# A change to a kernel

A Trainium2 kernel in Tile. Each change is traced through the code before it is run; then its result is given, and at the end why.

## The inputs

From the reference program:

~~~python
D_MODEL = 1024
BATCH = 1
SEQ = 256
DEPTH = 4
DEC_BATCH = 8
DEC_SEQ = 1
PAST_LEN = 2048
PAGE_SIZE = 128
N_MIXERS = 3
N_A = (DEPTH + 2) // 3
N_B = (DEPTH + 1) // 3
N_C = DEPTH // 3
CONV_A_W = 3
POOL_WINDOWS = (2, 4, 8, 16)
N_POOL_GROUPS = len(POOL_WINDOWS)
POOL_GROUP = D_MODEL // N_POOL_GROUPS
POOL_HIST = max(POOL_WINDOWS) - 1
CONV_C_W = 31
C_INNER = D_MODEL
MLP_HIDDEN = 4 * D_MODEL
EPS = 1e-6
kernel_name = "hybrid_conv_pool_conformer_decoder_step"
_first_inputs = setup_inputs
_narrow_inputs = setup_inputs
~~~

The reference program's inputs, by name, type and shape:

~~~text
x_prompt: float32 [1, 256, 1024]
x_sample: float32 [8, 1, 1024]
state_conv_a: float32 [2, 8, 2, 1024]
state_pool: float32 [1, 8, 15, 1024]
state_conv_c: float32 [1, 8, 30, 1024]
norm_mix_g: float32 [4, 1024]
norm_mlp_g: float32 [4, 1024]
norm_final_g: float32 [1024]
a_w_in: float32 [2, 1024, 3072]
a_conv_w: float32 [2, 3, 1024]
a_w_out: float32 [2, 1024, 1024]
b_w_group: float32 [1, 4, 256, 256]
b_scale: float32 [1, 1024]
c_w_pw1: float32 [1, 1024, 2048]
c_b_pw1: float32 [1, 2048]
c_conv_w: float32 [1, 31, 1024]
c_conv_b: float32 [1, 1024]
c_ln_g: float32 [1, 1024]
c_ln_b: float32 [1, 1024]
c_w_pw2: float32 [1, 1024, 1024]
c_b_pw2: float32 [1, 1024]
mlp_w1: float32 [4, 1024, 4096]
mlp_w2: float32 [4, 4096, 1024]
~~~

## The kernel

This version passes the check below.

~~~python
from contextlib import ExitStack
import concourse.bass as bass
import concourse.tile as tile
from concourse import mybir
from concourse._compat import with_exitstack
from concourse.masks import make_identity
F32 = mybir.dt.float32
F32R = mybir.dt.float32r
AF = mybir.ActivationFunctionType
ALU = mybir.AluOpType
D = 1024
NB = D // 128
SEQ = 256
DB = 8
T = SEQ + DB
EPS = 1e-6
HID = 4096
RING = 5
STAGE = 3
@with_exitstack
def decoder_trunk(ctx: ExitStack, tc: tile.TileContext, i, o):
    nc = tc.nc
    P = 128
    const = ctx.enter_context(tc.tile_pool(name="const", bufs=1))
    wst = ctx.enter_context(tc.tile_pool(name="wst", bufs=STAGE))
    wsp = ctx.enter_context(tc.tile_pool(name="wsp", bufs=RING))
    act = ctx.enter_context(tc.tile_pool(name="act", bufs=1))
    tmp = ctx.enter_context(tc.tile_pool(name="tmp", bufs=2))
    io = ctx.enter_context(tc.tile_pool(name="io", bufs=2))
    pmm = ctx.enter_context(tc.tile_pool(name="pmm", bufs=6, space=bass.MemoryType.PSUM))
    pst = ctx.enter_context(tc.tile_pool(name="pst", bufs=1, space=bass.MemoryType.PSUM))
    ptp = ctx.enter_context(tc.tile_pool(name="ptp", bufs=1, space=bass.MemoryType.PSUM))
    ctx.enter_context(tc.manual_schedule())
    ident = const.tile([P, P], F32, name="ident")
    ones = const.tile([P, P], F32, name="ones")
    scratch = const.tile([P, 1], F32, name="scratch")
    def unit(w, r0, c0):
        return w[r0:r0 + 1024, c0:c0 + 256].rearrange("(k p) c -> p k c", p=P)
    units = []
    def mixer_units(layer):
        kind = layer % 3
        if kind == 0:
            w, wo = i["a_w_in"][layer // 3], i["a_w_out"][layer // 3]
            for j in range(4):
                for part in (1, 2, 0):
                    units.append(unit(w, 0, part * D + j * 256))
            for j in range(4):
                units.append(unit(wo, 0, j * 256))
        elif kind == 1:
            units.append(i["b_w_group"][0].rearrange("g (k p) e -> p (g k) e", p=P))
        else:
            for j in range(4):
                for part in (1, 0):
                    units.append(unit(i["c_w_pw1"][0], 0, part * D + j * 256))
            for j in range(4):
                units.append(unit(i["c_w_pw2"][0], 0, j * 256))
    def mlp_units(layer):
        for h in range(2):
            for j in range(8):
                units.append(unit(i["mlp_w1"][layer], 0, h * 2048 + j * 256))
            for j in range(4):
                for g in range(2):
                    units.append(unit(i["mlp_w2"][layer], h * 2048 + g * 1024, j * 256))
    for layer in range(4):
        mixer_units(layer)
        mlp_units(layer)
    staged = {}
    split = {}
    background = []
    nxt_load = [0]
    nxt_split = [0]
    taken = [0]
    lo_engine = [nc.vector]
    def load_to(n):
        while nxt_load[0] < min(n, len(units)):
            u = nxt_load[0]
            t = wst.tile([P, 8, 256], F32, tag="wst", name="wst")
            if u == 0:
                nc.sync.dma_start(out=t[:, 0:4], in_=units[u][:, 0:4])
                load_xin(1)
                nc.sync.dma_start(out=t[:, 4:8], in_=units[u][:, 4:8])
            else:
                nc.sync.dma_start(out=t, in_=units[u])
            staged[u] = t
            nxt_load[0] += 1
    def split_to(n):
        while nxt_split[0] < min(n, len(units)):
            u = nxt_split[0]
            nxt_split[0] += 1
            background.extend((u, k) for k in range(0, 8, 2))
    def piece(u, k):
        if k == 0:
            load_to(u + STAGE)
            split[u] = (
                wsp.tile([P, 8, 256], F32R, tag="whi", name="whi"),
                wsp.tile([P, 8, 256], F32R, tag="wlo", name="wlo"),
            )
        st, (hi, lo) = staged[u], split[u]
        nc.scalar.copy(hi[:, k:k + 2], st[:, k:k + 2])
        (nc.gpsimd if u in (2, 3) else lo_engine[0]).tensor_tensor(
            out=lo[:, k:k + 2], in0=st[:, k:k + 2], in1=hi[:, k:k + 2].bitcast(F32), op=ALU.subtract
        )
        if k == 6:
            staged.pop(u)
    def pump(n, more=True):
        n += min(n, max(0, len(background) - 4)) * more
        for _ in range(min(n, len(background))):
            piece(*background.pop(0))
    def next_unit(begun=False):
        u = taken[0]
        taken[0] += 1
        while background and background[0][0] <= u and not begun:
            piece(*background.pop(0))
        split.pop(u - 1, None)
        return split[u]
    def done_units():
        split_to(taken[0] + RING)
    tails = []
    def tick():
        while tails:
            tails.pop(0)()
    later = []
    lag = [0]
    def run_later(n):
        for _ in range(min(n, len(later))):
            later.pop(0)()
    def mm(ps, w, c, k, xh, xl, n, first, last):
        hi, lo = w
        s = slice(c * P, (c + 1) * P)
        nc.tensor.matmul(ps[:, :n], hi[:, k, s], xh[:, :n], start=first, stop=False)
        nc.tensor.matmul(ps[:, :n], hi[:, k, s], xl[:, :n], start=False, stop=False)
        nc.tensor.matmul(ps[:, :n], lo[:, k, s], xh[:, :n], start=False, stop=last)
    def psum():
        return pmm.tile([P, 512], F32, tag="mm", name="mm")
    nc.gpsimd.memset(ones, 1.0)
    make_identity(nc, ident)
    xin = wsp.tile([P, 2, D], F32, tag="whi", name="xin")
    early = wsp.tile([P, 2, D], F32, tag="wlo", name="early")
    xs, sta = early[:DB, 0], early[:32, 1]
    vrows = io.tile([P, 5, P], F32, tag="io", name="vrows")
    pv = const.tile([P, 424], F32, name="pv")
    def load_xin(h):
        s = slice(h * 512, (h + 1) * 512)
        nc.sync.dma_start(out=xin[:, :, s], in_=i["x_prompt"][0, :, s].rearrange("(b p) d -> p b d", p=P))
    def load_vec(slot, r0, v):
        nc.sync.dma_start(out=vrows[r0:r0 + v.shape[0], slot, :], in_=v)
    def rows(ap):
        return ap.rearrange("l (k p) -> (l k) p", p=P)
    load_xin(0)
    nc.sync.dma_start(out=vrows[0:32, 0, :], in_=rows(i["norm_mix_g"]))
    nc.sync.dma_start(out=xs, in_=i["x_sample"].rearrange("b l d -> (b l) d"))
    load_to(2)
    cw = i["c_conv_w"][0].rearrange("t (k p) -> (t k) p", p=P)
    load_vec(1, 0, i["a_conv_w"].rearrange("l t (k p) -> (l t k) p", p=P))
    load_vec(1, 48, rows(i["norm_mlp_g"]))
    load_vec(1, 80, i["norm_final_g"].rearrange("(k p) -> k p", p=P))
    load_vec(1, 88, rows(i["b_scale"]))
    for r0, name in ((0, "c_b_pw1"), (16, "c_conv_b"), (24, "c_ln_g"), (32, "c_ln_b"), (40, "c_b_pw2")):
        load_vec(2, r0, rows(i[name]))
    load_vec(3, 0, cw[0:128])
    load_vec(4, 0, cw[128:248])
    nc.sync.dma_start(out=sta, in_=i["state_conv_a"].rearrange("l b t d -> (l b t) d"))
    V0 = {"mix": 0, "acw": 32, "mlp": 80, "fin": 112, "bsc": 120, "bpw1": 128, "cb": 144, "lng": 152, "lnb": 160,
          "bpw2": 168, "ccw": 176}
    def col(name, k):
        c = V0[name] + k
        return pv[:, c:c + 1]
    def vectors(slots):
        for slot, n, c0 in slots:
            ps = psum()
            nc.tensor.transpose(ps[:, 0:n], vrows[0:n, slot, :], ident[:n, :n])
            nc.vector.tensor_copy(out=pv[:, c0:c0 + n], in_=ps[:, 0:n])
    xall = act.tile([P, NB, T], F32, name="xall")
    x = [xall[:, k, :] for k in range(NB)]
    xh = [act.tile([P, T + DB], F32R, name=f"xh{k}") for k in range(NB)]
    xl = [act.tile([P, T + DB], F32R, name=f"xl{k}") for k in range(NB)]
    acc = act.tile([P, T], F32, name="acc")
    r = act.tile([P, T], F32, name="r")
    r2 = act.tile([P, T], F32, name="r2")
    def split_x(src, g, h, l):
        if g is None:
            nc.scalar.copy(h, src)
            tails.append(
                lambda: nc.vector.tensor_tensor(out=l, in0=src, in1=h.bitcast(F32), op=ALU.subtract)
            )
        else:
            nc.scalar.activation(h, src, AF.Copy, scale=g)
            tails.append(
                lambda: nc.vector.scalar_tensor_tensor(
                    out=l, in0=src, scalar=g, in1=h.bitcast(F32), op0=ALU.mult, op1=ALU.subtract
                )
            )
    def add_square(k):
        if k == 0:
            nc.scalar.activation(acc, x[k], AF.Square)
        else:
            sq = tmp.tile([P, T], F32, tag="sq", name="sq")
            nc.scalar.activation(sq, x[k], AF.Square)
            nc.gpsimd.tensor_tensor(out=acc, in0=acc, in1=sq, op=ALU.add)
    def x_ready(k, g):
        split_x(x[k], g(k), xh[k][:, :T], xl[k][:, :T])
        add_square(k)
    def rsqrt(v, s, out):
        nc.scalar.activation(s, v, AF.Sqrt)
        nc.vector.reciprocal(out, s)
        nc.vector.tensor_tensor(out=s, in0=out, in1=out, op=ALU.mult)
        nc.vector.scalar_tensor_tensor(out=s, in0=s, scalar=-0.5, in1=v, op0=ALU.mult, op1=ALU.mult)
        nc.vector.scalar_tensor_tensor(out=out, in0=s, scalar=1.5, in1=out, op0=ALU.add, op1=ALU.mult)
    def mean(out, sums):
        nc.vector.tensor_scalar(out=out, in0=sums, scalar1=1.0 / D, scalar2=EPS, op0=ALU.mult, op1=ALU.add)
    def root_table():
        nc.scalar.activation(scratch, ones[:, 0:1], AF.Sqrt)
    def root_tiles(n):
        return (
            tmp.tile([P, n], F32, tag="rv", name="rv", bufs=1),
            tmp.tile([P, n], F32, tag="rs", name="rs", bufs=1),
        )
    def stat_chain():
        ss = pst.tile([P, T], F32, tag="st", name="st")
        nc.tensor.matmul(ss, ones, acc, start=True, stop=True)
        v, s = root_tiles(T)
        mean(v, ss)
        rsqrt(v, s, r)
    def opening_unit(uh, ul, parts=None):
        w = next_unit(parts is not None)
        pss = [psum(), psum()]
        for k in range(NB):
            if parts:
                parts(k)
            elif k == NB - 1:
                tick()
            for c in range(2):
                mm(pss[c], w, c, k, uh[k], ul[k], T, k == 0, k == NB - 1)
        done_units()
        return pss
    def behind(evac, c, ps, flush=False, splits=2):
        if len(later) > lag[0]:
            run_later(1)
        rest = evac(c, ps)
        if flush:
            rest()
            tick()
            pump(splits, False)
        else:
            pump(splits)
            tick()
            rest()
    def blocks(uh, ul, evac, flush=False):
        w = next_unit()
        for c in range(2):
            ps = psum()
            for k in range(NB):
                mm(ps, w, c, k, uh[k], ul[k], T, k == 0, k == NB - 1)
            if c == 1:
                done_units()
            behind(evac, c, ps, flush and c == 1)
    def ahead(uh, ul, between):
        w = next_unit()
        pss = [psum(), psum()]
        for c in range(2):
            for k in range(NB):
                mm(pss[c], w, c, k, uh[k], ul[k], T, k == 0, k == NB - 1)
            if c == 0:
                between()
        done_units()
        return pss
    def opened(pss, evac):
        for c in range(2):
            behind(evac, c, pss[c])
    def wave(n, uh, ul, before, pss=None):
        ws = [next_unit() for _ in range(n)]
        pss = pss or [psum() for _ in range(2 * n)]
        for k in range(NB):
            before(k)
            for lows in (False, True):
                for j, ps in enumerate(pss):
                    (hi, lo), s = ws[j // 2], slice(j % 2 * P, (j % 2 + 1) * P)
                    if lows:
                        nc.tensor.matmul(ps[:, :T], hi[:, k, s], ul[k][:, :T], start=False, stop=k == NB - 1)
                    else:
                        nc.tensor.matmul(ps[:, :T], hi[:, k, s], uh[k][:, :T], start=k == 0, stop=False)
                        nc.tensor.matmul(ps[:, :T], lo[:, k, s], uh[k][:, :T], start=False, stop=False)
        done_units()
        return pss
    def load_x(k):
        ps = psum()
        s = slice(k * P, (k + 1) * P)
        nc.tensor.transpose(ps[:, 0:128], xin[:, 0, s], ident)
        nc.tensor.transpose(ps[:, 128:256], xin[:, 1, s], ident)
        nc.tensor.transpose(ps[:, 256:264], xs[:, s], ident[:DB, :DB])
        nc.vector.tensor_copy(out=x[k], in_=ps[:, :T])
        tick()
        g = col("mix", k)
        nc.scalar.activation(xh[k][:, :T], ps[:, :T], AF.Copy, scale=g)
        tails.append(
            lambda: nc.vector.scalar_tensor_tensor(
                out=xl[k][:, :T], in0=x[k], scalar=g, in1=xh[k][:, :T].bitcast(F32), op0=ALU.mult, op1=ALU.subtract
            )
        )
    apre = [const.tile([P, NB, DB], F32, name=f"apre{l}") for l in range(2)]
    cpre = const.tile([P, NB, DB], F32, name="cpre")
    held = {}
    def prepare_a():
        st = sta
        ps = psum()
        for k in range(NB):
            nc.tensor.transpose(ps[:, k * 32:(k + 1) * 32], st[:, k * P:(k + 1) * P], ident[:32, :32])
        sa = tmp.tile([P, NB, 2, DB, 2], F32, tag="sa", name="sa", bufs=1)
        nc.vector.tensor_copy(out=sa.rearrange("p k l b t -> p (k l b t)"), in_=ps[:, :256])
        for l in range(2):
            part = tmp.tile([P, NB, DB], F32, tag="sp", name="sp", bufs=1)
            for t, dst in ((0, part), (1, apre[l])):
                c0 = V0["acw"] + (l * 3 + t) * 8
                wt = pv[:, c0:c0 + 8].rearrange("p (k o) -> p k o", o=1).to_broadcast([P, NB, DB])
                nc.gpsimd.tensor_tensor(out=dst, in0=sa[:, :, l, :, t], in1=wt, op=ALU.mult)
            nc.gpsimd.tensor_tensor(out=apre[l], in0=apre[l], in1=part, op=ALU.add)
    def selector(name, n, skip, width):
        t = const.tile([n * width, n], F32, name=name)
        nc.gpsimd.memset(t, 1.0)
        nc.gpsimd.affine_select(
            out=t, in_=t, compare_op=ALU.is_ge, fill=0.0, base=-skip, pattern=[[-width, n]], channel_multiplier=1
        )
        nc.gpsimd.affine_select(
            out=t, in_=t, compare_op=ALU.is_ge, fill=0.0, base=width - 1, pattern=[[width, n]], channel_multiplier=-1
        )
        return t
    band = {}
    def pool_bands(g):
        if g == 0:
            band["steps"] = band_steps()
        band["steps"][g]()
    def band_steps():
        edge = const.tile([P, 15], F32, name="edge")
        nc.gpsimd.memset(edge, 1.0)
        nc.gpsimd.affine_select(
            out=edge, in_=edge, compare_op=ALU.is_ge, fill=0.0, base=0, pattern=[[1, 15]], channel_multiplier=-1
        )
        count = const.tile([P, 15], F32, name="count")
        for c in range(15):
            nc.gpsimd.affine_select(
                out=edge[:, c:c + 1], in_=edge[:, c:c + 1], compare_op=ALU.not_equal, fill=-float(c), base=-c,
                pattern=[[0, 1]], channel_multiplier=1,
            )
            nc.gpsimd.memset(count[:, c:c + 1], 1.0 / (c + 1.0))
        band["count"] = count
        def build(g):
            win = 2 << g
            t = tmp.tile([P, T], F32, tag="sa", name="bnd", bufs=1)
            nc.gpsimd.memset(t[:, 0:256], 1.0 / win)
            for c0, n, lag_ in ((0, 128, 0), (128, 112, 16), (240, 16, 16)):
                part = t[:, c0:c0 + n]
                for base, step in ((lag_, 1), (win - 1 - lag_, -1)):
                    nc.gpsimd.affine_select(
                        out=part, in_=part, compare_op=ALU.is_ge, fill=0.0, base=base, pattern=[[step, n]],
                        channel_multiplier=-step,
                    )
                nc.gpsimd.affine_select(
                    out=part, in_=part, compare_op=ALU.not_equal, fill=1.0 / win - 1.0, base=lag_, pattern=[[1, n]],
                    channel_multiplier=-1,
                )
            nc.gpsimd.tensor_copy(out=t[:, 0:win - 1], in_=edge[:, 0:win - 1])
            few = t[:, 256:T]
            nc.gpsimd.memset(few, 0.0)
            for base, value in ((32, 1.0 / win - 1.0), (40, 1.0 / win)):
                nc.gpsimd.affine_select(
                    out=few, in_=few, compare_op=ALU.not_equal, fill=value, base=base, pattern=[[1, DB]],
                    channel_multiplier=-1,
                )
            band[g] = t
        def rounded(g):
            t = band[g]
            band[g] = act.tile([P, T], F32R, tag=f"gs{g}", name=f"band{g}")
            nc.scalar.copy(band[g], t)
        def step(g):
            def run():
                if g > 0:
                    rounded(g - 1)
                if g < 4:
                    build(g)
            return run
        return [step(g) for g in range(5)]
    def load_b():
        held["b"] = io.tile([120, D], F32, tag="io", name="stb")
        nc.sync.dma_start(out=held["b"], in_=i["state_pool"][0].rearrange("b t d -> (b t) d"))
        held["sel"] = [selector(f"selb{g}", DB, 16 - (2 << g), 15) for g in range(4)]
    def prepare_b():
        st, sel = held.pop("b"), held.pop("sel")
        ps = psum()
        for k in range(NB):
            nc.tensor.matmul(ps[:, k * DB:(k + 1) * DB], st[:, k * P:(k + 1) * P], sel[k // 2], start=True, stop=True)
        bpre = tmp.tile([P, NB, DB], F32, tag="sp", name="bpre", bufs=1)
        nc.vector.tensor_copy(out=bpre.rearrange("p k b -> p (k b)"), in_=ps[:, :64])
        for k in range(NB):
            split_x(bpre[:, k, :], None, xh[k][:, T:], xl[k][:, T:])
        tick()
    def load_c(h):
        if h == 0:
            held["w"] = io.tile([120, D], F32, tag="io", name="wrow")
            for b in range(4):
                nc.sync.dma_start(out=held["w"][30 * b:30 * b + 30, :], in_=i["c_conv_w"][0, 0:30, :])
            held["sel"] = selector("selc", 4, 0, 30)
        st = io.tile([120, D], F32, tag="io", name="stc")
        nc.sync.dma_start(out=st, in_=i["state_conv_c"][0, 4 * h:4 * h + 4].rearrange("b t d -> (b t) d"))
        held["c"] = st
    def prepare_c(h):
        st = held.pop("c")
        nc.gpsimd.tensor_tensor(out=st, in0=st, in1=held["w"], op=ALU.mult)
        def sums():
            ps = psum()
            for k in range(NB):
                nc.tensor.matmul(
                    ps[:, k * 4:(k + 1) * 4], st[:, k * P:(k + 1) * P], held["sel"], start=True, stop=True
                )
            nc.vector.tensor_copy(
                out=cpre[:, :, 4 * h:4 * h + 4], in_=ps[:, :32].rearrange("p (k b) -> p k b", k=NB)
            )
        later.append(sums)
    class RowsOut:
        def __init__(self, finish, scale=None):
            self.finish, self.scale = finish, scale
        def put(self, k, src):
            if k == 0:
                self.t = io.tile([P, D], F32, tag="io", name="rows")
            if k % 4 == 0:
                self.ps = ptp.tile([P, 512], F32, tag="tp", name="tp")
            c = (k % 4) * P
            nc.tensor.transpose(self.ps[:, c:c + P], src, ident)
            if k % 4 == 3:
                dst = self.t[:, (k - 3) * P:(k + 1) * P]
                if self.scale is None:
                    nc.scalar.copy(dst, self.ps)
                else:
                    nc.scalar.activation(dst, self.ps, AF.Copy, scale=self.scale)
            if k == NB - 1:
                self.finish(self.t)
    def add_x(k, ps, ready, bias=None):
        if bias is None:
            nc.vector.tensor_tensor(out=x[k], in0=ps[:, :T], in1=x[k], op=ALU.add)
        else:
            nc.vector.scalar_tensor_tensor(
                out=x[k], in0=ps[:, :T], scalar=bias, in1=x[k], op0=ALU.add, op1=ALU.add
            )
        return lambda: ready(k)
    def hidden(n):
        return (
            [act.tile([P, T], F32R, tag=f"uh{m}", name=f"uh{m}") for m in range(n)],
            [act.tile([P, T], F32R, tag=f"ul{m}", name=f"ul{m}") for m in range(n)],
        )
    def mixer_a(l, ready, parts=None, extra=None):
        uh, ul = hidden(NB)
        def finish(t):
            nc.gpsimd.dma_start(out=o["new_conv_a_prompt"][l, 0], in_=t[118:120, :])
            nc.gpsimd.dma_start(out=o["new_conv_a_sample"][l, :, 1, :], in_=t[120:128, :])
        out_rows = RowsOut(finish)
        cs, zs, chs = {}, {}, {}
        def evac_c(e, ps):
            t1 = tmp.tile([P, T], F32, tag="t1", name="t1")
            nc.vector.tensor_tensor(out=t1, in0=ps[:, :T], in1=r2, op=ALU.mult)
            cs[e] = t1
            return lambda: None
        def evac_h(e, ps):
            ch = tmp.tile([P, 2 + T], F32, tag="ch", name="ch", bufs=3)
            nc.gpsimd.memset(ch[:, 0:2], 0.0)
            nc.vector.tensor_tensor(out=ch[:, 2:2 + T], in0=ps[:, :T], in1=cs.pop(e), op=ALU.mult)
            z = tmp.tile([P, T], F32, tag="z", name="z")
            def more():
                for t in (1, 0):
                    nc.vector.scalar_tensor_tensor(
                        out=z[:, :SEQ], in0=ch[:, t:t + SEQ], scalar=col("acw", (l * 3 + t) * 8 + e),
                        in1=z[:, :SEQ], op0=ALU.mult, op1=ALU.add,
                    )
                nc.gpsimd.tensor_tensor(out=z[:, SEQ:], in0=z[:, SEQ:], in1=apre[l][:, e, :], op=ALU.add)
                nc.gpsimd.tensor_tensor(out=z, in0=z, in1=r, op=ALU.mult)
            def rest():
                nc.scalar.activation(z, ch[:, 2:2 + T], AF.Copy, scale=col("acw", (l * 3 + 2) * 8 + e))
                tails.append(more)
            zs[e] = z
            chs[e] = ch
            return rest
        def evac_b(e, ps):
            later.append(lambda ch=chs.pop(e): out_rows.put(e, ch[:, 2 + T - P:2 + T]))
            u = tmp.tile([P, T], F32, tag="u", name="u")
            nc.vector.tensor_tensor(out=u, in0=ps[:, :T], in1=zs.pop(e), op=ALU.mult)
            return lambda: split_x(u, None, uh[e], ul[e])
        def scales():
            stat_chain()
            nc.vector.tensor_tensor(out=r2, in0=r, in1=r, op=ALU.mult)
        for j in range(4):
            for part in (evac_c, evac_h, evac_b):
                ev = lambda c, ps: part(2 * j + c, ps)
                if j == 0 and part is evac_c:
                    pss = opening_unit(xh, xl, parts)
                    if not extra:
                        scales()
                        opened(pss, ev)
                elif j == 0 and part is evac_h and extra:
                    second = ahead(xh, xl, lambda: extra(scales))
                    for some, part_ in ((pss, evac_c), (second, evac_h)):
                        for c in range(2):
                            rest = part_(c, some[c])
                            tick()
                            rest()
                else:
                    blocks(xh, xl, ev, j == 3 and part is evac_b)
        pss = opening_unit(uh, ul)
        opened(pss, lambda c, ps: add_x(c, ps, ready))
        for j in range(1, 4):
            blocks(uh, ul, lambda c, ps: add_x(2 * j + c, ps, ready), j == 3)
    def mixer_b(g_mix, ready):
        wh, wl = next_unit()
        spans = [(0, 128), (112, 128), (224, 48)]
        y, yh, yl = {}, {}, {}
        def products(h):
            for b, (c0, n) in enumerate(spans):
                ps = y[h, b] = psum()
                for g in (2 * h, 2 * h + 1):
                    dst = ps[:n, (g % 2) * 256:(g % 2) * 256 + 256]
                    for k in (2 * g, 2 * g + 1):
                        a, al = xh[k][:, c0:c0 + n], xl[k][:, c0:c0 + n]
                        nc.tensor.matmul(dst, a, wh[:, k], start=k == 2 * g, stop=False)
                        nc.tensor.matmul(dst, a, wl[:, k], start=False, stop=False)
                        nc.tensor.matmul(dst, al, wh[:, k], start=False, stop=k == 2 * g + 1)
        ss = pst.tile([P, T], F32, tag="st", name="st")
        rb = const.tile([P, 4], F32, name="rb")
        v, s = root_tiles(4)
        nc.gpsimd.memset(v, 1.0)
        products(0)
        for c, (c0, n) in enumerate([(0, 128), (112, 128), (T - 128, 128), (224, T - 224)]):
            nc.tensor.matmul(ss[:n, c:c + 1], acc[:, c0:c0 + n], ones[:, 0:1], start=True, stop=True)
        tick()
        mean(v[:, 0:3], ss[:, 0:3])
        mean(v[:T - 224, 3:4], ss[:T - 224, 3:4])
        rsqrt(v, s, rb)
        products(1)
        done_units()
        keep = []
        for k in range(NB):
            t = act.tile([P, P], F32, tag=f"u{'hl'[k % 2]}{12 + k // 2}", name=f"keep{k}")
            nc.gpsimd.tensor_tensor(out=t, in0=x[k][:, T - P:T], in1=g_mix(k).to_broadcast([P, P]), op=ALU.mult)
            keep.append(t)
        def rows_split(g):
            for b, (c0, n) in enumerate(spans):
                src = y[g // 2, b][:n, (g % 2) * 256:(g % 2) * 256 + 256]
                scale = rb[:n, (0, 1, 3)[b]:(0, 1, 3)[b] + 1]
                h = yh[g, b] = act.tile([P, 256], F32R, tag=f"uh{3 * g + b}", name=f"yh{3 * g + b}")[:n]
                l = yl[g, b] = act.tile([P, 256], F32R, tag=f"ul{3 * g + b}", name=f"yl{3 * g + b}")[:n]
                nc.scalar.activation(h, src, AF.Copy, scale=scale)
                nc.vector.scalar_tensor_tensor(
                    out=l, in0=src, scalar=scale, in1=h.bitcast(F32), op0=ALU.mult, op1=ALU.subtract
                )
        pair = {}
        maps = [(0, 128), (128, 112), (240, 24)]
        nxt = [psum() for _ in range(4)]
        def place(e, j):
            c0, n = maps[j]
            if e % 2 and j == 2:
                return nxt[0][:, T + e // 2 * 24:T + (e // 2 + 1) * 24]
            return pair[e // 2][:, e % 2 * T + c0:e % 2 * T + c0 + n]
        def pool(e):
            g, c = divmod(e, 2)
            for j, (c0, n) in enumerate(maps):
                rows_ = spans[j][1]
                for y_ in (yh, yl):
                    nc.tensor.matmul(
                        place(e, j), y_[g, j][:, c * P:(c + 1) * P], band[g][:rows_, c0:c0 + n],
                        start=y_ is yh, stop=y_ is yl,
                    )
        def pool_pair(g):
            pair[g] = (
                ptp.tile([P, 512], F32, tag="tp", name="tp") if g == 0
                else pst.tile([P, 512], F32, tag="st", name="st") if g == 1 else psum()
            )
            pool(2 * g)
            pool(2 * g + 1)
        def cut(g):
            n = (2 << g) - 1
            for q in range(2):
                f = pair[g][:, q * T:q * T + n]
                nc.vector.tensor_tensor(out=f, in0=f, in1=band["count"][:, 0:n], op=ALU.mult)
        def put(e):
            ps = pair[e // 2]
            for c0, n, src in (
                ((0, T, ps[:, 0:T]),) if e % 2 == 0 else ((0, 240, ps[:, T:T + 240]), (240, 24, place(e, 2)))
            ):
                xe = x[e][:, c0:c0 + n]
                nc.vector.scalar_tensor_tensor(
                    out=xe, in0=src, scalar=col("bsc", e), in1=xe, op0=ALU.mult, op1=ALU.add
                )
            tick()
            ready(e)
        for g in range(4):
            rows_split(g)
        for g in range(4):
            pool_pair(g)
        cut(0)
        put(0)
        def finish(t):
            nc.gpsimd.dma_start(out=o["new_pool_prompt"][0, 0], in_=t[105:120, :])
            nc.gpsimd.dma_start(out=o["new_pool_sample"][0, :, 14, :], in_=t[120:128, :])
        out_rows = RowsOut(finish, rb[:, 2:3])
        def before(k):
            if k < 7:
                if k % 2 == 0 and k < 6:
                    cut(k // 2 + 1)
                put(k + 1)
            else:
                tick()
            if k > 3:
                out_rows.put(2 * k - 8, keep[2 * k - 8])
                out_rows.put(2 * k - 7, keep[2 * k - 7])
        return wave(2, xh, xl, before, nxt)
    PE0 = 5
    wd = {}
    def prepare_taps():
        taps = pv[:, V0["ccw"]:V0["ccw"] + 248].rearrange("p (t e) -> p t e", e=8)[:, :, PE0:]
        n = NB - PE0
        wd["w"] = const.tile([P, 31, n, 2], F32, name="wd")
        h, l = (wd["w"][:, :, :, q:q + 1].rearrange("p t e o -> p t (e o)") for q in range(2))
        round_ = tmp.tile([P, 31, n], F32R, tag="sa", name="wdr", bufs=1)
        nc.scalar.copy(round_, taps)
        nc.scalar.copy(h, round_.bitcast(F32))
        nc.vector.tensor_tensor(out=l, in0=taps, in1=h, op=ALU.subtract)
        bias = pv[:, V0["cb"]:V0["cb"] + 8].rearrange("p (k o) -> p k o", o=1).to_broadcast([P, NB, DB])
        nc.gpsimd.tensor_tensor(out=cpre, in0=cpre, in1=bias, op=ALU.add)
    def mixer_c(ready):
        lo_engine[0] = nc.gpsimd
        def finish(t):
            nc.gpsimd.dma_start(out=o["new_conv_c_prompt"][0, 0], in_=t[90:120, :])
            nc.gpsimd.dma_start(out=o["new_conv_c_sample"][0, :, 29, :], in_=t[120:128, :])
        out_rows = RowsOut(finish)
        run_later(len(later))
        lag[0] = 3
        dt = {}
        gb = [act.tile([P, 30 + T], F32, tag=f"ul{NB + e}", name=f"gb{e}") for e in range(NB)]
        zs = const.tile([P, NB, DB], F32, name="zs")
        zb, gh, gl, sg = {}, {}, {}, {}
        todo = {}
        last = [None]
        def z(e):
            return zb[e % 3][:, (e // 3) * SEQ:(e // 3 + 1) * SEQ] if e < PE0 else zb[e][:, :SEQ]
        def do_taps(n, even=False):
            for _ in range(n):
                free = [e for e in todo if todo[e]]
                if not free:
                    return
                others = [e for e in free if e != last[0]] or free
                e = max(others, key=lambda e: len(todo[e])) if even and last[0] == 2 else min(others)
                last[0] = e
                t = todo[e].pop(0)
                nc.vector.scalar_tensor_tensor(
                    out=z(e), in0=gb[e][:, t:t + SEQ], scalar=col("ccw", t * 8 + e), in1=z(e),
                    op0=ALU.mult, op1=ALU.add,
                )
        diags, made = {}, [0]
        taps = [(e, t) for e in range(PE0, NB) for t in range(31)]
        def diag_tag(n):
            if n < NB:
                return f"uh{NB + n}"
            n -= NB
            return f"u{'hl'[n % 2]}{n // 2 % 8}"
        def make_diag():
            n = made[0]
            if n == len(taps):
                return
            made[0] += 1
            e, t = taps[n]
            d = act.tile([P, 2, P], F32R, tag=diag_tag(n), name=f"diag{n}")
            w = wd["w"][:, t, e - PE0, :]
            if n >= 24 and n % 5 in (1, 3):
                nc.gpsimd.tensor_tensor(
                    out=d, in0=ident.rearrange("p (o c) -> p o c", o=1).to_broadcast([P, 2, P]),
                    in1=w.rearrange("p (q o) -> p q o", o=1).to_broadcast([P, 2, P]), op=ALU.mult,
                )
            else:
                for q in range(2):
                    nc.scalar.activation(d[:, q], ident, AF.Copy, scale=w[:, q:q + 1])
            diags[e, t] = d
        def sample_sum(e):
            t1 = tmp.tile([P, DB], F32, tag="zs", name="zs1")
            nc.gpsimd.tensor_tensor(
                out=t1, in0=gb[e][:, 30 + SEQ:], in1=col("ccw", 30 * 8 + e).to_broadcast([P, DB]), op=ALU.mult
            )
            nc.gpsimd.tensor_tensor(out=zs[:, e, :], in0=t1, in1=cpre[:, e, :], op=ALU.add)
        def evac_g(e, ps):
            t1 = tmp.tile([P, T], F32, tag="t1", name="t1")
            nc.vector.tensor_tensor(out=t1, in0=ps[:, :T], in1=r, op=ALU.mult)
            sg[e] = tmp.tile([P, T], F32, tag="u", name="u")
            do_taps(5)
            return lambda: nc.scalar.activation(sg[e], t1, AF.Sigmoid, bias=col("bpw1", 8 + e))
        def evac_a(e, ps):
            t1 = tmp.tile([P, T], F32, tag="t1", name="t1")
            nc.vector.tensor_tensor(out=t1, in0=ps[:, :T], in1=r, op=ALU.mult)
            nc.gpsimd.memset(gb[e][:, 0:30], 0.0)
            nc.vector.scalar_tensor_tensor(
                out=gb[e][:, 30:], in0=t1, scalar=col("bpw1", e), in1=sg.pop(e), op0=ALU.add, op1=ALU.mult
            )
            later.append(lambda: out_rows.put(e, gb[e][:, 30 + T - P:]))
            def rest():
                if e < PE0:
                    if e < 3:
                        zb[e] = psum()
                    nc.scalar.activation(
                        z(e), gb[e][:, 30:30 + SEQ], AF.Identity, scale=col("ccw", 30 * 8 + e), bias=col("cb", e)
                    )
                    todo[e] = list(range(30))
                else:
                    gh[e] = act.tile([P, 30 + SEQ], F32R, tag=f"gs{2 * (e - PE0)}", name=f"gh{e}")
                    gl[e] = act.tile([P, 30 + SEQ], F32R, tag=f"gs{2 * (e - PE0) + 1}", name=f"gl{e}")
                    nc.scalar.copy(gh[e], gb[e][:, :30 + SEQ])
                    tails.append(
                        lambda: nc.vector.tensor_tensor(
                            out=gl[e], in0=gb[e][:, :30 + SEQ], in1=gh[e].bitcast(F32), op=ALU.subtract
                        )
                    )
                if e > 0:
                    for _ in range(4 if e < 4 else 3):
                        make_diag()
                sample_sum(e)
                do_taps(4)
            return rest
        for j in range(4):
            for part in (evac_g, evac_a):
                ev = lambda c, ps: part(2 * j + c, ps)
                if j == 0 and part is evac_g:
                    pss = opening_unit(xh, xl)
                    stat_chain()
                    opened(pss, ev)
                else:
                    blocks(xh, xl, ev)
        tick()
        def conv_step(e, t):
            if t == 0:
                zb[e] = psum()
            while (e, t) not in diags:
                make_diag()
            ps, d = zb[e], diags.pop((e, t))
            a, al = gh[e][:, t:t + SEQ], gl[e][:, t:t + SEQ]
            nc.tensor.matmul(ps[:, :SEQ], d[:, 0], a, start=t == 0, stop=False)
            nc.tensor.matmul(ps[:, :SEQ], d[:, 0], al, start=False, stop=False)
            nc.tensor.matmul(ps[:, :SEQ], d[:, 1], a, start=False, stop=t == 30)
            if made[0] - 16 <= (e - PE0) * 31 + t:
                make_diag()
        mu = tmp.tile([P, T], F32, tag="mu", name="mu", bufs=1)
        some = 2
        def first_mean():
            for e in range(NB):
                dt[e] = act.tile([P, T], F32, tag=f"uh{NB + e}", name=f"d{e}")
            ss = pst.tile([P, T], F32, tag="st", name="st")
            for e in range(some):
                nc.scalar.copy(dt[e][:, :SEQ], z(e))
                nc.gpsimd.tensor_copy(out=dt[e][:, SEQ:], in_=zs[:, e, :])
            def means():
                ss = pst.tile([P, T], F32, tag="st", name="st")
                for e in range(some):
                    nc.tensor.matmul(ss, ones, dt[e], start=e == 0, stop=e == some - 1)
                return ss
            return means
        sums = {}
        def apart(e):
            if e < PE0:
                nc.vector.tensor_tensor(out=dt[e][:, :SEQ], in0=z(e), in1=mu[:, :SEQ], op=ALU.subtract)
            else:
                nc.vector.scalar_tensor_tensor(
                    out=dt[e][:, :SEQ], in0=z(e), scalar=col("cb", e), in1=mu[:, :SEQ], op0=ALU.add, op1=ALU.subtract
                )
            nc.gpsimd.tensor_tensor(out=dt[e][:, SEQ:], in0=zs[:, e, :], in1=mu[:, SEQ:], op=ALU.subtract)
            sq = gb[e][:, :T]
            nc.scalar.activation(sq, dt[e], AF.Square)
            summing.append((e, sq))
        def add_sums():
            if not sums:
                sums["d"] = ptp.tile([P, 512], F32, tag="tp", name="tp")
                sums["q"] = pst.tile([P, T], F32, tag="st", name="st")
            e, sq = summing.pop(0)
            first, final = counted[0] == 0, counted[0] == NB - 1
            counted[0] += 1
            nc.tensor.matmul(sums["d"][:, :T], ones, dt[e], start=first, stop=final)
            nc.tensor.matmul(sums["q"], ones, sq, start=first, stop=final)
        summing, counted = [], [0]
        total, done = sum(len(v) for v in todo.values()), 0
        for n, (e, t) in enumerate(taps):
            conv_step(e, t)
            if n % 8 == 7:
                pump(1)
            if n >= 24 and n % 4 == 0:
                run_later(1)
            want = total * (n + 1) // len(taps)
            do_taps(want - done, not (todo[0] or todo[1]))
            done = want
            if n == 84:
                root_table()
            if n == 52:
                means = first_mean()
            if n == 60:
                ss = means()
            if n == 66:
                nc.vector.tensor_scalar_mul(mu, ss, 1.0 / (P * some))
            for at, e in ((68, 0), (71, 1), (74, 5), (78, 6), (84, 2)):
                if n == at:
                    apart(e)
                if n == at + 8:
                    add_sums()
        run_later(NB)
        for e in (3, 4, 7):
            apart(e)
        for e in range(3):
            add_sums()
        pump(len(background))
        lo_engine[0] = nc.vector
        keep_clock(32)
        lag[0] = 0
        v, s = root_tiles(T)
        rz = tmp.tile([P, T], F32, tag="rz", name="rz", bufs=1)
        m2 = tmp.tile([P, T], F32, tag="sq", name="m2")
        nc.vector.tensor_scalar_mul(mu, sums["d"][:, :T], 1.0 / D)
        nc.scalar.activation(m2, sums["d"][:, :T], AF.Square, scale=1.0 / D)
        mean(v, sums["q"])
        nc.vector.tensor_tensor(out=v, in0=v, in1=m2, op=ALU.subtract)
        rsqrt(v, s, rz)
        for e in range(NB):
            nc.gpsimd.tensor_tensor(out=dt[e], in0=dt[e], in1=mu, op=ALU.subtract)
        uh, ul = hidden(NB)
        st = {}
        def normed(e):
            nc.vector.tensor_tensor(out=dt[e], in0=dt[e], in1=rz, op=ALU.mult)
            s = tmp.tile([P, T], F32, tag="sgm", name="sgm", bufs=3)
            nc.scalar.activation(s, dt[e], AF.Sigmoid, scale=col("lng", e), bias=col("lnb", e))
            y = gb[e][:, :T]
            if e == 0:
                nc.vector.tensor_scalar(
                    out=y, in0=dt[e], scalar1=col("lng", e), scalar2=col("lnb", e), op0=ALU.mult, op1=ALU.add
                )
            else:
                nc.scalar.activation(y, dt[e], AF.Identity, scale=col("lng", e), bias=col("lnb", e))
            st[e] = s
        def gated(e):
            s = st.pop(e)
            nc.vector.tensor_tensor(out=dt[e], in0=gb[e][:, :T], in1=s, op=ALU.mult)
            split_x(dt[e], None, uh[e], ul[e])
        def before(k):
            if k == 0:
                normed(0)
                gated(0)
                normed(1)
            if k + 2 < NB:
                normed(k + 2)
            tick()
            if k + 1 < NB:
                gated(k + 1)
        pss = wave(3, uh, ul, before)
        for e, ps in enumerate(pss):
            behind(lambda c, ps: add_x(c, ps, ready, col("bpw2", c)), e, ps, False, 0)
        blocks(uh, ul, lambda c, ps: add_x(6 + c, ps, ready, col("bpw2", 6 + c)), True)
    def mlp(ready, tasks={}, opening=None):
        for h in range(2):
            uh, ul = hidden(2 * NB)
            def evac(m, ps):
                t1 = tmp.tile([P, T], F32, tag="t1", name="t1")
                nc.vector.scalar_tensor_tensor(
                    out=t1, in0=ps[:, :T], scalar=0.0, in1=r, op0=ALU.max, op1=ALU.mult
                )
                def rest():
                    u = tmp.tile([P, T], F32, tag="u", name="u")
                    nc.scalar.activation(u, t1, AF.Square)
                    split_x(u, None, uh[m], ul[m])
                return rest
            j = 0
            while j < 8:
                for task in tasks.get((h, j), ()):
                    task()
                if h == 0 and j == 0:
                    pss = opening or opening_unit(xh, xl)
                    stat_chain()
                    for m, ps in enumerate(pss):
                        behind(evac, m, ps)
                    j += len(pss) // 2
                else:
                    blocks(xh, xl, lambda c, ps: evac(2 * j + c, ps))
                    j += 1
            def summed(e, ps):
                if h == 1:
                    return add_x(e, ps, ready)
                nc.vector.tensor_tensor(out=x[e], in0=ps[:, :T], in1=x[e], op=ALU.add)
                return lambda: None
            for j in range(4):
                ps2 = [psum(), psum()]
                for g in range(2):
                    w = next_unit()
                    for c in range(2):
                        for k in range(NB):
                            kk = g * NB + k
                            mm(ps2[c], w, c, k, uh[kk], ul[kk], T, kk == 0, kk == 15)
                        if c == 1:
                            done_units()
                        if g == 0:
                            behind(lambda c, ps: lambda: None, c, None)
                        else:
                            behind(summed, 2 * j + c, ps2[c], h == 1 and j == 3 and c == 1)
    def gains(name, layer):
        return lambda k: x_ready(k, lambda e: col(name, layer * 8 + e))
    def keep_clock(n):
        warm = psum()
        for _ in range(n):
            nc.tensor.matmul(warm[:, 0:128], ones, ones, start=True, stop=True)
    root_table()
    keep_clock(7)
    vectors([(0, 32, 0)])
    split_to(RING)
    for k in range(3):
        load_x(k)
    piece(*background.pop(0))
    load_x(3)
    tick()
    piece(*background.pop(0))
    keep_clock(3)
    for k in range(4):
        add_square(k)
    def first_parts(k):
        if k in (2, 3):
            load_x(2 * k)
            load_x(2 * k + 1)
            tick()
            piece(*background.pop(0))
        if k == 5:
            for n in range(4):
                piece(*background.pop(0))
                add_square(4 + n)
    def pass_states():
        nc.gpsimd.dma_start(out=o["new_conv_a_sample"][:, :, 0, :], in_=i["state_conv_a"][:, :, 1, :])
        nc.gpsimd.dma_start(out=o["new_pool_sample"][0, :, 0:14, :], in_=i["state_pool"][0, :, 1:15, :])
        nc.gpsimd.dma_start(out=o["new_conv_c_sample"][0, :, 0:29, :], in_=i["state_conv_c"][0, :, 1:30, :])
    def after_first(scales):
        vectors([(1, 96, 32), (2, 48, 128), (3, 128, 176), (4, 120, 304)])
        prepare_a()
        for n in range(8):
            piece(*background.pop(0))
        scales()
    mixer_a(0, gains("mlp", 0), first_parts, after_first)
    tasks = {(0, 1): [pass_states], (0, 2): [load_b], (1, 6): [prepare_b]}
    for g, at in enumerate(((0, 2), (0, 4), (0, 6), (1, 0), (1, 2))):
        tasks.setdefault(at, []).append(lambda g=g: pool_bands(g))
    mlp(gains("mix", 1), tasks)
    opening = mixer_b(lambda k: col("mix", 8 + k), gains("mlp", 1))
    mlp(
        gains("mix", 2),
        {(1, 0): [lambda: load_c(0)], (1, 3): [lambda: prepare_c(0)], (1, 5): [lambda: load_c(1)],
         (1, 7): [lambda: prepare_c(1), lambda: later.append(prepare_taps)]},
        opening,
    )
    mixer_c(gains("mlp", 2))
    mlp(gains("mix", 3))
    mixer_a(1, gains("mlp", 3))
    starts = [0, 128, T - P]
    back, ys = {}, []
    def to_rows(k):
        h, c = divmod(k, 4)
        if k == 0:
            ys.extend(io.tile([P, D], F32, tag="io", name=f"ys{b}") for b in range(2))
            ys.append(wst.tile([P, 2, D], F32, tag="wst", name="ys2")[:, 0])
        for b, c0 in enumerate(starts):
            if c == 0:
                back[h, b] = psum()
            nc.tensor.transpose(back[h, b][:, c * P:(c + 1) * P], x[k][:, c0:c0 + P], ident)
            if k == 3:
                nc.scalar.copy(ys[b][:, 0:512], back[h, b])
    def last_ready(k):
        add_square(k)
        nc.scalar.activation(x[k], x[k], AF.Copy, scale=col("fin", k))
        later.append(lambda: to_rows(k))
    mlp(last_ready)
    ss = pst.tile([P, T], F32, tag="st", name="st")
    for b, c0 in enumerate(starts):
        nc.tensor.matmul(ss[:, b:b + 1], acc[:, c0:c0 + P], ones[:, 0:1], start=True, stop=True)
    run_later(NB)
    rt = tmp.tile([P, 3], F32, tag="rt", name="rt", bufs=1)
    v, s = root_tiles(3)
    mean(v, ss[:, 0:3])
    rsqrt(v, s, rt)
    for b in range(3):
        scale = rt[:, b:b + 1]
        nc.vector.tensor_scalar_mul(ys[b][:, 0:512], ys[b][:, 0:512], scale)
        nc.scalar.activation(ys[b][:, 512:1024], back[1, b], AF.Copy, scale=scale)
        if b < 2:
            nc.sync.dma_start(out=o["y_prompt"][0, b * P:(b + 1) * P], in_=ys[b])
        else:
            nc.scalar.dma_start(out=o["y_sample"].rearrange("b l d -> (b l) d"), in_=ys[b][120:128, :])
_INS = ['x_prompt', 'x_sample', 'state_conv_a', 'state_pool', 'state_conv_c', 'norm_mix_g', 'norm_mlp_g',
        'norm_final_g', 'a_w_in', 'a_conv_w', 'a_w_out', 'b_w_group', 'b_scale', 'c_w_pw1', 'c_b_pw1', 'c_conv_w',
        'c_conv_b', 'c_ln_g', 'c_ln_b', 'c_w_pw2', 'c_b_pw2', 'mlp_w1', 'mlp_w2']
_OUTS = [('y_prompt', (1, 256, 1024)), ('y_sample', (8, 1, 1024)), ('new_conv_a_prompt', (2, 1, 2, 1024)),
         ('new_conv_a_sample', (2, 8, 2, 1024)), ('new_pool_prompt', (1, 1, 15, 1024)),
         ('new_pool_sample', (1, 8, 15, 1024)), ('new_conv_c_prompt', (1, 1, 30, 1024)),
         ('new_conv_c_sample', (1, 8, 30, 1024))]
def kernel(**inputs):
    import numpy as _np
    import concourse.bacc as _bacc
    import concourse.tile as _tile
    from concourse import mybir as _mybir
    from concourse.bass_utils import run_bass_kernel_spmd as _run
    nc = _bacc.Bacc("TRN2", target_bir_lowering=False, num_devices=1)
    arrays, ins, outs = {}, {}, {}
    for name in _INS:
        a = _np.ascontiguousarray(inputs[name])
        arrays[f"in_{name}_dram"] = a
        ins[name] = nc.dram_tensor(f"in_{name}_dram", a.shape, _mybir.dt.from_np(a.dtype), kind="ExternalInput").ap()
    for name, shape in _OUTS:
        outs[name] = nc.dram_tensor(f"out_{name}_dram", shape, _mybir.dt.float32, kind="ExternalOutput").ap()
    with _tile.TileContext(nc) as tc:
        decoder_trunk(tc, ins, outs)
    r = _run(nc, [arrays], core_ids=[0])
    return tuple(r.results[0][f"out_{name}_dram"] for name, _ in _OUTS)
~~~

## The check

Each version is built for the chip and then run in the instruction-level simulator with its race detector on. The run must end, and the outputs must be finite and agree with the reference within bounds. A version can fail by a data race, a semaphore race, a deadlock, NaN or inf, wrong values, a read of memory that it has not written, or a refusal by the build. The simulator fills memory that was never written with NaN and refuses most reads of bytes that still belong to an earlier tile. Tile gives a tile its slot at its first write; tiles of one tag take their slots in the order in which the code first writes them, while other ready work may be reordered; a deadlock over slots is found when the kernel is built.

## Change 1, to the kernel above

~~~diff
--- before.py
+++ after.py
@@ -548,13 +548,16 @@
                 nc.vector.scalar_tensor_tensor(
                     out=l, in0=src, scalar=scale, in1=h.bitcast(F32), op0=ALU.mult, op1=ALU.subtract
                 )
+                if b == 1:
+                    tick()
         pair = {}
         maps = [(0, 128), (128, 112), (240, 24)]
         nxt = [psum() for _ in range(4)]
         def place(e, j):
             c0, n = maps[j]
             if e % 2 and j == 2:
-                return nxt[0][:, T + e // 2 * 24:T + (e // 2 + 1) * 24]
+                g = e // 2
+                return nxt[0][:, T + g * 24:T + g * 24 + 24] if g < 2 else pair[0][:, g * 24:g * 24 + 24]
             return pair[e // 2][:, e % 2 * T + c0:e % 2 * T + c0 + n]
         def pool(e):
             g, c = divmod(e, 2)
@@ -588,22 +591,31 @@
                 )
             tick()
             ready(e)
-        for g in range(4):
-            rows_split(g)
-        for g in range(4):
-            pool_pair(g)
-        cut(0)
-        put(0)
+        def put_pair(g):
+            cut(g)
+            put(2 * g)
+            put(2 * g + 1)
+        rows_split(0)
+        rows_split(1)
+        pool_pair(0)
+        pool_pair(1)
+        put_pair(0)
+        rows_split(2)
         def finish(t):
             nc.gpsimd.dma_start(out=o["new_pool_prompt"][0, 0], in_=t[105:120, :])
             nc.gpsimd.dma_start(out=o["new_pool_sample"][0, :, 14, :], in_=t[120:128, :])
         out_rows = RowsOut(finish, rb[:, 2:3])
         def before(k):
-            if k < 7:
-                if k % 2 == 0 and k < 6:
-                    cut(k // 2 + 1)
-                put(k + 1)
-            else:
+            if k == 1:
+                put_pair(1)
+                rows_split(3)
+            if k == 2:
+                pool_pair(2)
+                put_pair(2)
+            if k == 3:
+                pool_pair(3)
+            if k == 4:
+                put_pair(3)
                 tick()
             if k > 3:
                 out_rows.put(2 * k - 8, keep[2 * k - 8])
~~~

### Trace

1. The hunks, in order.
   - `rows_split` gains `if b == 1: tick()`, which runs pending `tails` (the late `xl` writes).
   - `place` sends the last 24 columns of odd e to `nxt[0]` for g < 2 and to `pair[0][:, g * 24:...]` (tag "tp") for g = 2, 3.
   - The block of four `rows_split`, four `pool_pair`, `cut(0)`, `put(0)` becomes `rows_split(0)`, `rows_split(1)`, `pool_pair(0)`, `pool_pair(1)`, `put_pair(0)`, `rows_split(2)`.
   - `before(k)` now does `put_pair(1)` and `rows_split(3)` at k = 1, `pool_pair(2)` and `put_pair(2)` at k = 2, `pool_pair(3)` at k = 3, `put_pair(3)` and `tick()` at k = 4. Tag "mm" (6 banks) is touched through the changed lifetimes of `y`, `nxt` and `pair`.

2. Are the `xl[k]` written before the wave reads them? `put(0)` leaves tail 0. `put(1)` ticks it and leaves tail 1. `rows_split(2)` at b = 1 ticks tail 1. So k = 0 and k = 1 have xl[0] and xl[1]. At k = 1, `put(2)` and `put(3)` run: tail 2 is run by the tick in `put(3)` and tail 3 by `rows_split(3)` at b = 1. At k = 2, `put(5)` runs tail 4. At k = 4, `put(6)` runs tail 5, `put(7)` runs tail 6 and the final `tick()` runs tail 7. Every `ul[k]` is written before trip k, in code order. `products(0)` and `products(1)` read the old `xh`/`xl` earlier, so the overwrite comes after those reads.

3. Does the `place` change give right values? For e = 1 the columns are 264:288 of `nxt[0]`, for e = 3 they are 288:312; both are written by `pool` before the wave. For e = 5 they are 48:72 of `pair[0]`, for e = 7 they are 72:96. `put(0)` and `put(1)` have consumed `pair[0]` before trip 2 writes there. Each two-matmul group in `pool` starts and stops before another begins in its bank. The first of the wave's k = 0 matmuls into `nxt[0][:, :T]` has `start=True`; the Trainium skill's PSUM page says this clears has_written bits over the bank, not data, so 288:312 keeps its sums. Had e = 5 stayed in `nxt[0]`, its start would have cleared the wave's open group; the new line avoids that.

4. Tags "tp" and "st". `pair[0]` is last read by `put(7)` in trip 4, before `out_rows.put(0, ...)` first writes the next "tp" tile in the same trip. `pair[1]` takes "st" after `mean(v[:T - 224, 3:4], ss[...])` has read `ss`. No excess there.

5. Tag "mm", counted by hand with 6 slots. `products(0)` writes y[0,0], y[0,1], y[0,2]; `products(1)` writes y[1,0], y[1,1], y[1,2]. All 6 are taken. `rows_split(0)` and `rows_split(1)` are the last readers of y[0,*] (`y[g // 2, b]`), so 3 slots come free. `pool(1)` first writes `nxt[0]`: 4 of 6 live. `rows_split(2)` reads y[1,*], but `rows_split(3)` reads them again, so these 3 stay held.

6. Now wave trip k = 0. `before(0)` does nothing. With `lows` False, the PE writes j = 0 into `nxt[0]`, j = 1 into `nxt[1]` (5 live), j = 2 into `nxt[2]` (6 live), j = 3 into `nxt[3]`. This first write needs a seventh bank. Live are y[1,0], y[1,1], y[1,2], nxt[0], nxt[1], nxt[2]; the nxt tiles accumulate to k = 7. Only a y[1,b] can give a slot.

7. Who releases y[1,b]? `rows_split(3)`, which the code places in `before(1)`, behind all of trip 0. In the old code all four `rows_split` calls preceded any wave, so y was fully released before `nxt[1]`. Does the ACT/VectorE side reach `rows_split(3)` while the PE stands at `nxt[3]`? Ahead of it is `put_pair(1)`. `cut(1)` and `put(2)` touch `pair[1]`, finished before the wave. `put(3)` then reads `place(3, 2)`, which is `nxt[0][:, 288:312]`, on VectorE.

8. That read shares a bank and tile with the PE's trip-0 writes to `nxt[0][:, :T]`. Columns are disjoint (264 ends before 288), yet same-bank accesses of two engines within a tensor are serialized by bank, so `put(3)` waits for the trip-0 writes before it in code. The last of these is the `lows` True matmul for j = 0, which follows the j = 3 first write on the PE queue; the PSUM page says matmuls start and complete in program order.

9. The chain closes: `nxt[3]` waits for y[1,b]; y[1,b] waits for `rows_split(3)`; its VectorE instruction `scalar_tensor_tensor` reading `src` stands after `put(3)`, and its ScalarE activation stands after `x_ready(3)`, which needs x[3] from `put(3)`; `put(3)` waits for `nxt[0]`'s low matmul; that stands behind `nxt[3]`. In code order this is a cycle over slots.

10. Could reordering break it? By data alone, `rows_split(3)` depends only on y[1,*], `rb` and free act tags uh9..uh11 and ul9..ul11, so it could be hoisted ahead of `put(3)`. The kernel enters `tc.manual_schedule()`, whose body is not printed; its name and the hand-placed `tails`, `pump` and `keep_clock` suggest that the written order is kept. With the written order kept, no escape exists; this is the remaining doubt.

11. Remaining places: trip 2 and 3 need `pair[2]` and `pair[3]`, making 4 + 2 = 6 after y is gone, which fits. `keep` uses uh/ul 12 to 15 and `yh`/`yl` use 0 to 11, so those do not collide. `cut(g)` uses at most 15 columns of `count`, all written.

12. Weighing: values, tails and bits close. The fault met first is the seventh "mm" bank at `nxt[3]` in trip 0, whose releasing reader comes in trip 1 behind a read that waits on the same PE stream. The forecast is a slot deadlock, likely reported at build, with a pass possible only if the scheduler hoists `rows_split(3)`.

Verdict before the run: it deadlocks (chance of passing: 22 in 100).

### Result

The version deadlocked.

~~~text
DeadlockException: Deadlock detected!
Tile wst_4460 (needed by I-4461, InstDMACopy from kernel.py::83) is waiting for a slot of tag 'wst' (without tag= or offset=, a tile's tag is its name) of pool 'wst' (bufs=3); all of that tag's slots are held by wst_3881, wst_3949, wst_4021.
Tile mm_4142 (needed by I-4224, InstMatmult from kernel.py::281) is waiting for a slot of tag 'mm' (without tag= or offset=, a tile's tag is its name) of pool 'pmm' (bufs=6); all of that tag's slots are held by mm_4084, mm_4097, mm_4110, mm_4139, mm_4140, mm_4141.
If the tiles on a line above must be live at the same time, raise bufs= for their tag or give some of them another tag.
  line 1020, in kernel: with _tile.TileContext(nc) as tc:
~~~

## Trying a fix

Steps 6 to 9 found this: mm_4142 is `nxt[3]`, likely held off by y[1,0..2] (mm_4084, mm_4097, mm_4110) and nxt[0..2] (mm_4139 to mm_4141). `rows_split(3)` must precede the wave; the wst_4460 line likely follows from the stall.

~~~diff
--- before.py
+++ after.py
@@ -602,4 +602,5 @@
         put_pair(0)
         rows_split(2)
+        rows_split(3)
         def finish(t):
             nc.gpsimd.dma_start(out=o["new_pool_prompt"][0, 0], in_=t[105:120, :])
@@ -609,5 +610,4 @@
             if k == 1:
                 put_pair(1)
-                rows_split(3)
             if k == 2:
                 pool_pair(2)
~~~

All six y banks lose their last reader before the wave, so nxt takes four of 6 "mm" slots and pair[2], pair[3] the other two. Tail 3 now runs in `put(4)` at k = 2, still before trip 3 reads xl[3]; yh/yl 9 to 11 stay clear of keep 12 to 15. The remaining risk is a second fault in the shared `pair[0]` or `nxt[0]` columns, which look properly ordered. Chance of passing: 88 in 100.

The patched version passed the check.

The run confirms that releasing the y banks before the wave closes the deadlock; the patched version was not run on a chip. The patch cures the fault: `pool_pair(2)` and `pool_pair(3)` stay inside the wave, where the four `nxt` tiles with `pair[2]` and `pair[3]` need at most six banks. It gives up the place of `rows_split(3)` in trip 1, while `put_pair(1)` and the later pairs stay where the change put them. The two hunks move one call, so they belong together. The run shows that a place before the wave is enough; the "must" of the try goes further than that, since no other place was tried.

## Why change 1 failed

The rule comes from the message and the code: a tile of a full tag can be first written only once an earlier tile of that tag has had its last use, and, with the written order kept, that use must not wait for work queued behind the write. Before the change, all four `rows_split` calls preceded the wave, so every y bank had its last reader before the wave opened its new banks.

On a chip. The build stops while the instructions are being ordered, so no program exists and nothing reaches a chip.

The trace in hindsight. Steps 5 to 9 decided it: the seventh "mm" bank at `nxt[3]`, the holders of the other six, and the cycle through `put(3)`. The message confirms that all six slots were held when the next was asked for. Its numbers fit these holders: mm_4139 to mm_4142 are consecutive, as the four `psum()` calls of `nxt` are, and mm_4084, mm_4097 and mm_4110 lie 13 apart, as a tile and its twelve matmuls do in `products(1)`.

Step 10 left open whether `rows_split(3)` could be hoisted, resting on the unprinted body of `manual_schedule()`. The result settles that it was not hoisted, though not which rule kept it back.

The trace did not foresee the `wst` line. That line was gone once the banks were released, which fits a consequence of the same stall. The bank count of step 11 also fits the patched version, which keeps trips 2 and 3 as the change wrote them.

To carry over. When a change moves the last reader of PSUM tiles into a later trip of a loop, count that tag's slots at every first write in the earlier trips, and check whether the moved reader waits for work queued behind that write.
